# A change to a kernel

A Trainium2 kernel in raw Bass. Each change is traced through the code before it is run; then its result is given, and at the end why.

## The inputs

From the reference program:

~~~python
D_MODEL = 2048
BATCH = 1
SEQ = 512
DEPTH = 1
DEC_BATCH = 8
DEC_SEQ = 1
PAST_LEN = 2048
PAGE_SIZE = 128
HEAD_DIM = 128
N_HEADS = D_MODEL // HEAD_DIM
N_KV_HEADS = 4
KV_GROUP = N_HEADS // N_KV_HEADS
ATT_WIDTH = N_HEADS * HEAD_DIM
KV_WIDTH = N_KV_HEADS * HEAD_DIM
IDX_HEADS = 16
IDX_DIM = 128
IDX_SCALE = (IDX_HEADS * IDX_DIM) ** -0.5
TOPK_MAX = 256
Q_BLOCK = 128
POOL_WINDOWS = (2, 4, 8, 16)
POOL_GROUPS = 4
POOL_WIDTH = D_MODEL // 2
POOL_GROUP_DIM = POOL_WIDTH // POOL_GROUPS
POOL_STATE = max(POOL_WINDOWS) - 1
ROPE_THETA = 10000.0
EPS = 1e-6
IN_SIZES = (ATT_WIDTH, KV_WIDTH, KV_WIDTH, IDX_HEADS * IDX_DIM, IDX_DIM, IDX_HEADS,
            ATT_WIDTH, POOL_WIDTH, POOL_WIDTH, D_MODEL, D_MODEL)
IN_WIDTH = sum(IN_SIZES)
kernel_name = 'dsa_pool_gated_hybrid_step'
_drawn_inputs = setup_inputs
def setup_inputs(seed: int = 0) -> dict:
    key = jax.random.key(seed)
    ks = jax.random.split(key, 20)
    f = jnp.float32
    n_pages = PAST_LEN // PAGE_SIZE
    n_used = DEC_BATCH * n_pages
    n_pool = n_used + max(n_used // 4, 1)
    def nrm(k, shape, s):
        return jax.random.normal(k, shape, f) * s
    page_table = jax.random.permutation(ks[8], n_pool)[:n_used].reshape(DEC_BATCH, n_pages).astype(jnp.int32)
    return {
        'x_prompt': nrm(ks[0], (BATCH, SEQ, D_MODEL), 1.0),
        'x_sample': nrm(ks[1], (DEC_BATCH, DEC_SEQ, D_MODEL), 1.0),
        'c_prompt': nrm(ks[2], (BATCH, D_MODEL), 1.0),
        'c_sample': nrm(ks[3], (DEC_BATCH, D_MODEL), 1.0),
        'cache_k': nrm(ks[4], (DEPTH, n_pool, PAGE_SIZE, N_KV_HEADS, HEAD_DIM), 1.0),
        'cache_v': nrm(ks[5], (DEPTH, n_pool, PAGE_SIZE, N_KV_HEADS, HEAD_DIM), 1.0),
        'cache_kidx': nrm(ks[6], (DEPTH, n_pool, PAGE_SIZE, IDX_DIM), 1.0),
        'state_pool': nrm(ks[7], (DEPTH, DEC_BATCH, POOL_STATE, POOL_WIDTH), 1.0),
        'page_table': page_table,
        'g_norm': 1.0 + nrm(ks[9], (DEPTH, D_MODEL), 0.01),
        'w_ada': nrm(ks[10], (DEPTH, D_MODEL, 3 * D_MODEL), 0.5 * D_MODEL ** -0.5),
        'b_ada': nrm(ks[11], (DEPTH, 3 * D_MODEL), 0.01),
        'w_in': nrm(ks[12], (DEPTH, D_MODEL, IN_WIDTH), D_MODEL ** -0.5),
        'w_pool': nrm(ks[13], (DEPTH, POOL_GROUPS, POOL_GROUP_DIM, POOL_GROUP_DIM), POOL_GROUP_DIM ** -0.5),
        's_pool': 1.0 + nrm(ks[14], (DEPTH, POOL_WIDTH), 0.1),
        'w_a_proj': nrm(ks[15], (DEPTH, ATT_WIDTH, D_MODEL), ATT_WIDTH ** -0.5),
        'w_b_proj': nrm(ks[16], (DEPTH, POOL_WIDTH, D_MODEL), POOL_WIDTH ** -0.5),
        'w_out': nrm(ks[17], (DEPTH, D_MODEL, D_MODEL), D_MODEL ** -0.5),
        'g_final': 1.0 + nrm(ks[18], (D_MODEL,), 0.01),
    }
def setup_inputs(seed=0):
    import zlib
    import numpy as np
    out = dict(_drawn_inputs(seed))
    spreads = {}
    factors = {'g_norm': 5.916, 'b_ada': 4.969, 'g_final': 5.658}
    for name, (base, spread) in spreads.items():
        noise = np.random.default_rng([zlib.crc32(name.encode()), seed]).standard_normal(out[name].shape)
        drawn = base * np.exp(spread * noise) if base else spread * noise
        out[name] = __import__('jax').numpy.asarray(drawn.astype(out[name].dtype))
    for name, factor in factors.items():
        out[name] = (out[name] * factor).astype(out[name].dtype)
    return out
~~~

## The kernel

This version passes the check below. Parts that the changes do not touch are left out, as marked.

~~~python
from contextlib import ExitStack
import numpy as np
import concourse.bass as bass
import concourse.mybir as mybir
F32 = mybir.dt.float32
F32R = mybir.dt.float32r
BF16 = mybir.dt.bfloat16
U32 = mybir.dt.uint32
I32 = mybir.dt.int32
ALU = mybir.AluOpType
ACT = mybir.ActivationFunctionType
AX = mybir.AxisListType
P = 128
D = 2048
KT = D // P
SEQ = 512
NB = 8
TOK = SEQ + NB
HALF = TOK // 2
HEADS = 16
KVH = 4
# ... lines 22 to 29 left out
ATT_SCALE = P ** -0.5
IDX_SCALE = (HEADS * P) ** -0.5
MASKED = -1e30
TAKEN = -3e38
# ... lines 34 to 45 stand in the diff
S_AT = [(0, 0), (1, 0), (0, 128), (2, 0)]
PT_AT = {(qb, kb): sum(4 - k for k in range(kb)) + qb - kb for kb in range(4) for qb in range(kb, 4)}
class Chain:
    def __init__(self, eng, sem):
        self.eng, self.sem, self.base, self.k, self.per = eng, sem, 0, 0, None
    def count(self, ins):
        ins.then_inc(self.sem, 1)
        self.k += 1
    def step(self, ins):
        self.count(ins)
        self.eng.wait_ge(self.sem, self.at + self.k)
    at = 0
    def enter(self, i, first, per):
        self.base += self.k
        self.at = self.base + (i - first) * per
# ... lines 61 to 64 left out
        self.at, self.k = self.base, 0
ROW_GROUPS = (slice(0, 5, 4), slice(1, 2, 1), slice(2, 3, 1), slice(3, 4, 1))
def build(nc, t, out):
    ctx = ExitStack()
    sem_of = {}
    def sem(name):
        if name not in sem_of:
            sem_of[name] = ctx.enter_context(nc.semaphore(name))
        return sem_of[name]
    BASE = 16512
    def at(name, off, shape, dt=F32):
        size = int(np.prod(shape[1:])) * (2 if dt == BF16 else 4)
        assert off + size <= 229368 - BASE, (name, off, size)
        return nc.alloc_sbuf_tensor_at(name, shape, dt, offset=BASE + off)
# ... lines 79 to 84 left out
    A0 = 115712
# ... lines 86 to 92 stand in the diff
    xs = at("xs", A1, [NB, D])
    scoreS = at("scoreS", A1, [NB, PAST + 8])
    ys = at("ys", A1, [NB, D])
# ... lines 96 to 106 stand in the diff
    rows_cs = at("rows_cs", TAIL + 1664, [P, P])
    rows_cp = at("rows_cp", TAIL + 2176, [16, P])
    rows_b = at("rows_b", TAIL + 2688, [48, P])
    rows_gs = at("rows_gs", TAIL + 3200, [24, P])
# ... lines 111 to 116 left out
    qiT = [at(f"qiT{p}", A3 + 24672 + 2080 * p, [P, TOK]) for p in range(2)]
# ... lines 118 to 144 left out
    big1 = at("big1", A2, [P, KT, TOK])
    big2 = at("big2", A2 + 33280, [P, KT, TOK])
# ... lines 147 to 156 left out
    Z = A2 + 66560
# ... lines 158 to 162 left out
    ptf = at("ptf", TAIL + 2816, [NB, PAGES])
    pti = at("pti", TAIL + 2880, [NB, PAGES], I32)
    ksel = at("ksel", Z + 5216, [P, 2, 512])
# ... lines 166 to 176 stand in the diff
    gate_s = at("gate_s", A2 + 41472, [NB, D])
    gfin = at("gfin", A2 + 49664, [P, D])
    xch = at("xch", A2 + 57856, [P, 4, 512])
    sq_dump = at("sq_dump", Z + 8192, [P, 512])
    ssq = at("ssq", Z + 10240, [P, 5, 4])
# ... lines 182 to 187 left out
    mxq = misc[:, 88:92]
    nmq = misc[:, 92:96]
    sumq = misc[:, 96:100]
    rq = misc[:, 100:104]
    wiq = misc[:, 104:152]
    rcnt = misc[:, 152:216]
    own8 = misc[:, 216:224]
    wiD = misc[:, 224:232]
    sel8 = misc[0:16, 414:478]
    cT = misc[:, 240:384].rearrange("p (t b) -> p t b", b=9)
    newton = misc[:, 384:392]
# ... lines 199 to 204 stand in the diff
    ps = ctx.enter_context(nc.psum_tensor("ps", [P, 4, 512], F32))
    accv = [a[:, :, 0:HALF] for a in acc]
    modT = [acc[g % 2][:, 1, 128:200].rearrange("p (m t b) -> p m t b", m=2, b=9) for g in range(4)]
    xsT = acc[0][:, 1, 0:128].rearrange("p (t b) -> p t b", b=NB)
# ... lines 209 to 215 stand in the diff
    acc_free = [sem(f"acc_free{p}") for p in range(2)]
    S = sem
    w_in, w_ada, w_a, w_b, w_out = (t[n][0] for n in ("w_in", "w_ada", "w_a_proj", "w_b_proj", "w_out"))
    def cols(w, c):
        return w[:, bass.ds(c, P)].rearrange("(k p) n -> p k n", p=P)
    def quarter(w, kq, c):
        return w[kq * 512:(kq + 1) * 512, bass.ds(c, 512)].rearrange("(k p) n -> p k n", p=P)
    def halves(ap):
        return ap.rearrange("p (a n) -> p a n", a=2)
    block = ctx.enter_context(nc.Block())
    @block.sync
    def _(sp):
        def load(q, p, src, first=False):
            if not first:
                sp.wait_ge(lo_ready[p], q)
            k, n = src.shape[1], src.shape[2]
            dst = raw[p][:, 0:k * n].rearrange("p (k n) -> p k n", n=n)
            sp.dma_start(dst, src).then_inc(raw_landed[p], 16)
        def load_ada(u):
            if RING_USE[u]:
# ... lines 236 to 242 stand in the diff
                         (ident[:], t["k_ident"]),
                         (rows_b[:], t["b_ada"].rearrange("b (t p) -> (b t) p", p=P)),
                         (rows_gs[0:16, :], t["g_norm"].rearrange("b (t p) -> (b t) p", p=P)),
# ... lines 246 to 259 stand in the diff
            if u == ADA_UNITS - 4:
                sp.wait_ge(S("ring_done"), RING_LAST[0] + 1)
                load(Q_A, 0, cols(w_in, C_WI), first=True)
            if u == 1:
                sp.dma_start(xs[:], t["x_sample"].rearrange("b s d -> (b s) d")).then_inc(S("xs_landed"), 16)
# ... lines 265 to 273 stand in the diff
        sp.dma_start(cosT[:], t["k_cos"]).then_inc(S("rope_landed"), 16)
        sp.dma_start(sinT[:], t["k_sin"]).then_inc(S("rope_landed"), 16)
        with sp.Fori(0, 8) as i:
# ... lines 277 to 321 left out
        load(Q_F1, 1, cols(w_in, C_MA + P))
        with sp.Fori(1, 8) as i:
            load(Q_F1 + i, 0, cols(w_in, C_MA + 256 * i))
# ... lines 325 to 345 stand in the diff
                     ).then_inc(S("g_landed"), 16)
# ... lines 347 to 361 left out
    def _(pool):
# ... lines 363 to 367 left out
        pool.wait_ge(S("ring_done"), RING_LAST[4] + 1)
# ... lines 369 to 440 left out
    def _(act):
        def hi(q, p, first=False, n=2048):
            act.wait_ge(raw_landed[p], 16 * (q + 1))
            if not first:
                act.wait_ge(unit_done[p], q)
            nc.scalar.copy(whi[p][:, 0:n], raw[p][:, 0:n]).then_inc(hi_ready[p], 1)
        def root(n, c, summed, count):
# ... lines 448 to 454 stand in the diff
            act.wait_ge(S(f"x_landed{i}") if i < 4 else S("xs_landed"), 16)
            done = 0 if i == 4 else i + 1
            if done:
                act.wait_ge(S("ss_ready"), done)
            nc.scalar.activation(square_dump[0:n, :], x, ACT.Square, accum_out=ss[0:n, i:i + 1]
                                 ).then_inc(S("ss_ready"), 1)
            if i == 4:
                act.wait_ge(S("eps_ready"), 1)
            root(n, slice(i, i + 1), S("ss_ready"), done + 1)
        def x_columns(i):
            act.wait_ge(S("xT_done"), i + 1)
            for j in range(2):
                last = nc.scalar.copy(H[:, 4 * j:4 * j + 4, i * P:(i + 1) * P],
                                      ps[:, j, :].rearrange("p (k n) -> p k n", n=P))
# ... lines 469 to 477 stand in the diff
                nc.scalar.copy(act_hi[:, k, :], H[:, k, :]).then_inc(S("act_hi_ready"), 1)
# ... lines 479 to 500 stand in the diff
        def relu_scores(h, first=False):
# ... lines 502 to 512 left out
        relu_scores(0, first=True)
# ... lines 514 to 543 left out
        def body_c(h, first=False):
# ... lines 545 to 555 left out
            for b in range(4):
                bank, c = S_AT[b]
                w = (b + 1) * P
                last = nc.scalar.activation(prob[:, OFF[b]:OFF[b] + w], ps[:, bank, c:c + w], ACT.Exp,
                                            bias=nmq[:, b:b + 1], scale=ATT_SCALE, accum_out=sumq[:, b:b + 1])
# ... lines 561 to 565 left out
        body_c(0, first=True)
# ... lines 567 to 572 left out
        for g in range(4):
# ... lines 574 to 579 left out
            for j in range(2):
                act.wait_ge(unit_done[j], q + 2)
                if g or j:
                    act.wait_ge(S("pg_ready"), 2 * g + j)
                nc.scalar.activation(halves(e_back[:]), accv[j], ACT.Exp, scale=-1.0).then_inc(S("egb_ready"), 1)
                hi(q + 2, j)
                act.wait_ge(S("pg_ready"), 2 * g + j + 1)
                nc.scalar.copy(pool_hi[:, 2 * g + j, :], s_back[:]).then_inc(S("pool_hi_ready"), 1)
        act.wait_ge(S("pg_ready"), 8)
        def merge_b(j, first=False, n=1024):
# ... lines 590 to 593 left out
            nc.scalar.activation(halves(e_back[:]), accv[0], ACT.Exp, scale=-1.0).then_inc(acc_free[0], 1)
            hi(q + 1, 1, n=n)
        merge_b(0, first=True)
        with act.Fori(1, KT - 1) as j:
            merge_b(j)
# ... lines 599 to 605 stand in the diff
            for hf in range(2):
                act.dma_start(dst[:, hf, :], new[b:b + 1, :].broadcast_to([P, 512])).then_inc(landed, 16)
        for n in range(2 * (Q_F2 - Q_F1) + 1):
            if n == 3:
                act.wait_ge(S("out_front"), 6 * 16)
# ... lines 611 to 618 stand in the diff
                for k in range(8):
                    att_high(k)
            if n:
# ... lines 622 to 625 left out
                nc.scalar.activation(halves(e_back[:]), accv[p], ACT.Exp, scale=-1.0).then_inc(acc_free[p], 1)
            if 0 <= n - 5 < NB:
                act.wait_ge(S("sa_T"), n - 4)
                nc.scalar.copy(kselT[:, 0:2, :].rearrange("p a n -> p (a n)"), ps[:, 0, :]).then_inc(S("sa_ka"), 1)
                if n - 4 < NB:
                    new_rows(ksel, out["k_s"], n - 4, S("ksel_new"))
                if n > 5:
                    act.wait_ge(S("sa_pv"), n - 5)
# ... lines 634 to 640 left out
        act.wait_ge(unit_done[1], Q_G)
# ... lines 642 to 647 left out
        nc.scalar.copy(sm[:, :, 0:NB], big2[:, :, SEQ:TOK]).then_inc(S("sm_hi_ready"), 1)
        def out_squares(c, first=False, final=False):
# ... lines 650 to 654 left out
            for n, i in enumerate(order):
# ... lines 656 to 663 left out
                nc.scalar.activation(sq_dump[0:parts, :], src, ACT.Square,
                                     accum_out=ssq[0:parts, i, bass.ds(c, 1)]).then_inc(S("ssy_ready"), 1)
                if final and i:
                    norm_group(n - 1)
        def norm_group(g):
            rows = ROW_GROUPS[g]
            root(P, rows, S("ssy_sum"), g + 1)
            act.wait_ge(S("rstd_ready"), g + 1)
# ... lines 672 to 678 stand in the diff
        out_squares(3, final=True)
    @block.vector
    def _(dve):
        v = nc.vector
        chain = Chain(dve, sem("dve_chain"))
        step = chain.step
        def inverse_root(n, c, count):
            var, root, tmp = ss[0:n, c], rstd[0:n, c], newton[0:n, c]
            dve.wait_ge(S("root_ready"), count)
            step(v.tensor_scalar(var, var, 1.0 / D, EPS, ALU.mult, ALU.add))
            step(v.reciprocal(root, root))
            step(v.tensor_tensor(tmp, root, root, ALU.mult))
            step(v.tensor_tensor(tmp, tmp, var, ALU.mult))
# ... lines 692 to 699 stand in the diff
        step(last)
        pg = pgf[:].rearrange("p n b -> p (n b)")
        step(v.scalar_tensor_tensor(pg, pg, 32.0, lane.broadcast_to([P, 4 * NB]), ALU.mult, ALU.add))
        v.tensor_copy(pgr[:], pg).then_inc(S("pgr_ready"), 1)
        dve.wait_ge(S("rows_T"), 1)
# ... lines 705 to 711 stand in the diff
            step(inverse_root(P, slice(i, i + 1), i + 2))
            v.tensor_scalar(x_tok[:, i, :], x_tok[:, i, :], rstd[:, i:i + 1], None, ALU.mult
                            ).then_inc(S("xhat_ready"), 1)
        def x_columns(i):
            dve.wait_ge(S("xT_done"), i + 1)
            for j in range(2, 4):
# ... lines 718 to 735 stand in the diff
        dve.wait_ge(S("xT_dve"), 4)
# ... lines 737 to 740 left out
        def modulate(g):
# ... lines 742 to 744 left out
            dve.wait_ge(S("mod_T"), 2 * g + 2)
# ... lines 746 to 767 left out
        def rope(q, p, fills, dst, ready, ready_n):
# ... lines 769 to 773 left out
            dve.wait_ge(acc_free[p], fills + 1)
            v.tensor_tensor(dst, dst, swp[:], ALU.add).then_inc(ready, 1)
            dve.wait_ge(ready, ready_n)
        dve.wait_ge(unit_done[0], Q_A + 1)
        v.tensor_scalar(halves(wiT[:]), accv[0][0:HEADS], IDX_SCALE, None, ALU.mult).then_inc(acc_free[0], 1)
# ... lines 779 to 784 left out
        def add_scores(h, first=False):
# ... lines 786 to 793 left out
        def index_query(i, p, first=False):
            h = 2 * i + p
            if not first:
# ... lines 797 to 803 stand in the diff
        v.tensor_tensor(wiD, ps[:, 3, 48:56], own8, ALU.mult).then_inc(S("wiD_ready"), 1)
# ... lines 805 to 807 left out
        index_query(0, 1, first=True)
        add_scores(0, first=True)
# ... lines 810 to 868 left out
        def body_c(h, first=False):
            q = Q_C + h
# ... lines 871 to 877 stand in the diff
                pt_copy(h)
            step(v.max_index(idx8[:], max8[0:NB], a))
            chain.count(v.tensor_copy(idxS[:, bass.ds(8 * h, 8)], idx8[:]))
# ... lines 881 to 886 left out
            v.tensor_tensor(halves(silu_ga[:, h, :]), accv[1], halves(ebuf[:]), ALU.mult).then_inc(acc_free[1], 1)
            dve.wait_ge(acc_free[1], N_C + h + 1)
            v.tensor_copy(sgaS[:, h, :], silu_ga[:, h, SEQ:TOK]).then_inc(S("sga_ready"), 1)
# ... lines 890 to 896 left out
            v.tensor_scalar(nmq, mxq, -ATT_SCALE, None, ALU.mult).then_inc(S("nm_ready"), 1)
# ... lines 898 to 904 left out
        body_c(0, first=True)
# ... lines 906 to 968 left out
        with dve.Fori(0, KT) as j:
# ... lines 970 to 979 left out
            dve.wait_ge(unit_done[1], Q_E + j + 1)
            v.tensor_tensor(halves(big2[:, j, :]), accv[1], halves(s_back[:]), ALU.mult).then_inc(acc_free[1], 1)
# ... lines 982 to 996 left out
        def att_low(k):
            dve.wait_ge(S("att_hi_ready"), k + 1)
            v.tensor_tensor(act_lo[:, k, 0:SEQ], att_stage[k % STAGES][:], act_hi[:, k, 0:SEQ].bitcast(F32), ALU.subtract)
            v.tensor_tensor(act_lo[:, k, SEQ:TOK], attS[:, k, :], act_hi[:, k, SEQ:TOK].bitcast(F32), ALU.subtract
                            ).then_inc(S("att_split"), 1)
        for n in range(2 * (Q_F2 - Q_F1) + 1):
# ... lines 1003 to 1014 stand in the diff
            if n:
                i, p = (n - 1) // 2, (n - 1) % 2
                dve.wait_ge(acc_free[p], N_F1 + i + 1)
                step(v.tensor_scalar(e_back[:], e_back[:], 1.0, None, ALU.add))
                v.reciprocal(big1[:, n - 1, :], e_back[:]).then_inc(S("sma_ready"), 1)
# ... lines 1020 to 1024 left out
                v.tensor_copy(r[5], r[3]).then_inc(S("rowf_ready"), 1)
# ... lines 1026 to 1052 stand in the diff
                            ).then_inc(S("m_split"), 1)
# ... lines 1054 to 1061 stand in the diff
            v.tensor_tensor(y, ps[:, i, :], gate_p[:, bass.ds(512 * c, 512)], ALU.mult).then_inc(S("y_free"), 1)
            dve.wait_ge(S("y_free"), 4 * c + i + 1)
            v.tensor_tensor(y, y, xch[:, i, :], ALU.add).then_inc(S("y_added"), 1)
        def sample_halves(c, done, count):
            dve.wait_ge(done, count)
            v.tensor_copy(srow[:], acc[0][0:16, 0, :]).then_inc(S("srow_ready"), 1)
        def sample_rows(c):
# ... lines 1069 to 1071 left out
            v.tensor_tensor(y, y, srow[0:NB, :], ALU.add).then_inc(S("ys_added"), 1)
# ... lines 1073 to 1118 left out
    def _(pe):
        mm = nc.tensor.matmul
        def tile(q, p, fills, kt=KT, hi_=act_hi, lo_=act_lo, parts=None, free=True, between=None,
                 early=None):
            if free:
                pe.wait_ge(acc_free[p], fills)
            if early is None:
                pe.wait_ge(lo_ready[p], q + 1)
            else:
                pe.wait_ge(S("lo_early"), early)
            for k in range(kt):
                if early is not None and k == 8:
                    pe.wait_ge(lo_ready[p], q + 1)
                if parts is not None:
                    pe.wait_ge(parts, k + 1)
                wh, wl = whi[p][:, k * P:(k + 1) * P], wlo[p][:, k * P:(k + 1) * P]
                for n, (w, x) in enumerate(((wh, hi_), (wh, lo_), (wl, hi_))):
                    for a in range(2):
                        last = mm(acc[p][:, a, 0:HALF], w, x[:, k, a * HALF:(a + 1) * HALF],
                                  start=(k == 0 and n == 0), stop=(k == kt - 1 and n == 2))
                if k == kt - 1:
                    last.then_inc(unit_done[p], 1)
                if between is not None and k % 4 == 3:
# ... lines 1142 to 1182 stand in the diff
                if i:
                    pe.wait_ge(S("xT_act"), i)
                    pe.wait_ge(S("xT_dve"), i)
# ... lines 1186 to 1192 stand in the diff
        def score(h, p):
# ... lines 1194 to 1255 left out
        for j in range(8):
            if j >= 6:
                pe.wait_ge(S("kv_ready"), j - 1)
            tile(Q_B + j // 2, j % 2, N_B + j // 2, free=j < 6,
                 between=(lambda s: chunk_stages(4 * j - 4 + s)) if j else None)
# ... lines 1261 to 1264 left out
        tile(Q_C, 0, N_C, between=lambda s: chunk_stages(CHUNKS - 4 + s))
# ... lines 1266 to 1275 left out
        for kv in range(KVH):
            tr(ps[0:NB, 0, kv * P:(kv + 1) * P], kT[:, kv, SEQ:TOK], ident[:])
        for kv in range(KVH):
# ... lines 1279 to 1364 left out
        def keys_T(b):
            pe.wait_ge(S("ksel_landed"), 32 * (b + 1))
            for kv in range(KVH):
                for hf in range(2):
                    last = tr(ps[:, kv // 2, (kv % 2) * 256 + hf * P:(kv % 2) * 256 + (hf + 1) * P],
                              ksel[:, hf, kv * P:(kv + 1) * P], ident[:])
            last.then_inc(S("sa_T"), 1)
        def sample_logits(b):
# ... lines 1373 to 1398 stand in the diff
            if part == 1 and 0 <= n - 6 < NB:
                sample_prob_T(n - 6)
            if part == 2 and 0 <= n - 6 < NB:
# ... lines 1402 to 1416 stand in the diff
        def out_chunk(c, first=False, final=False):
# ... lines 1418 to 1423 left out
            for kq, i in products:
# ... lines 1425 to 1427 left out
                if kq == 0:
# ... lines 1429 to 1432 left out
                    elif i in (0, 4):
                        pe.wait_ge(acc_free[0], N_G)
                        pe.wait_ge(S("attS_ready"), NB)
# ... lines 1436 to 1459 left out
        out_chunk(0, first=True)
# ... lines 1461 to 1471 left out
def shape_constants():
# ... lines 1473 to 1480 left out
    return {
        "k_cos": np.concatenate([cos, cos]), "k_sin": np.concatenate([sin, -sin]),
        "k_ident": np.eye(P, dtype=np.float32), "k_sel": sel,
# ... lines 1484 to 1489 stand in the diff
def kernel(**inputs):
# ... lines 1491 to 1501 left out
~~~

## The check

Each version is built for the chip and then run in the instruction-level simulator with its race detector on. The run must end, and the outputs must be finite and agree with the reference within bounds. A version can fail by a data race, a semaphore race, a deadlock, NaN or inf, wrong values, a read of memory that it has not written, or a refusal by the build. The simulator fills memory that was never written with NaN and refuses most reads of bytes that still belong to an earlier tile. The race detector takes semaphore waits and drains, with what follows from them, as order. Queue order serves between TensorE's matmuls and transposes, except in the row-tile case below; on another engine it does not order a compute instruction's write after an earlier compute instruction's read, whatever the distance. It also counts as data races, when nothing orders them, two engines on one PSUM bank and 32-partition quadrant, reads included; two matmuls from different row tiles of one tiling mode into one bank and quadrant; and two Pool instructions in which different Q7 cores both read or both write the same 16 partitions, the cores being counted from each operand's start partition. A wait on an engine's compute instruction covers its earlier compute instructions. Most reads of SBUF or PSUM bytes last written under another tensor's name are refused, padding included.

## Change 1, to the kernel above

~~~diff
--- before.py
+++ after.py
@@ -34,12 +34,14 @@
 C_Q, C_K, C_V, C_QI, C_KI, C_WI = 0, 2048, 2560, 3072, 5120, 5248
 C_GA, C_U, C_GB, C_MA, C_MB = 5264, 7312, 8336, 9360, 11408
 CHUNKS = 4 * NB
-ADA_CHUNKS = [8, 9, 10, 11, 4, 0, 5, 1, 6, 2, 7, 3]
+ADA_CHUNKS = [4, 0, 5, 1, 6, 2, 7, 3]
 RING = 6
 ADA_UNITS = 4 * len(ADA_CHUNKS)
 RING_AT = [u % RING if u < ADA_UNITS - 6 else (1, 3, 5)[u % 3] for u in range(ADA_UNITS)]
 RING_USE = [RING_AT[:u].count(RING_AT[u]) for u in range(ADA_UNITS)]
 RING_LAST = [max(u for u in range(ADA_UNITS) if RING_AT[u] == i) for i in range(RING)]
+STAGES = 8
+STAGE_ADA = [RING_AT.count(i) for i in range(STAGES)]
 Q_A, Q_B, Q_C, Q_D, Q_E, Q_F1, Q_F2, Q_G, Q_END = 0, 9, 13, 29, 37, 53, 61, 69, 77
 N_A, N_B, N_C, N_D, N_E, N_F1, N_F2, N_G = 0, 9, 11, 27, 35, 51, 59, 67
 OFF = [0, 128, 384, 768, 1280]
@@ -86,7 +88,7 @@
     ident = at("ident", A0, [P, P])
     identb = at("identb", A0 + 512, [P, P], BF16)
     misc = at("misc", A0 + 768, [P, 512])
-    qSm = at("qSm", A0 + 2816, [P, NB, KVH, HEADS])
+    qSm = at("qSm", A0 + 2816, [P, 528])
     sgaS = at("sgaS", A0 + 5376, [P, HEADS, NB])
     attS = at("attS", A0 + 5888, [P, HEADS, NB])
     A1 = A0 + 6400
@@ -96,11 +98,10 @@
     A2 = A1 + 8256
     TAIL = A2 + 78336
     ring = [at(f"ring{i}", 66560 + 8192 * i, [P, 2048]) for i in range(RING)]
-    gate_bias = at("gate_bias", 1024, [NB + 1, D])
-    gate_rows = at("gate_rows", 9216, [NB + 1, D])
     x_tok = at("x_tok", A2 + 8192, [P, 4, D])
     H = at("H", A2 + 40960, [P, KT, TOK])
-    modb = [at(f"modb{c}", A2 + 74240 + 2048 * c, [NB + 1, 512]) for c in range(2)]
+    modb = [at(f"modb{c}", A2 + 74240 + 2048 * c, [P, 512]) for c in range(2)]
+    cWide = at("cWide", A2, [P, KT, 32])
     mA = at("mA", TAIL, [P, KT, 9])
     mB = at("mB", TAIL + 576, [P, KT, 9])
     tri = at("tri", TAIL + 1152, [P, P])
@@ -166,11 +167,15 @@
     vsel = at("vsel", Z + 9312, [P, 2, 512])
     rowf = at("rowf", A1, [NB, 6, 256])
     kselT = at("kselT", A1, [P, KVH, 256])
-    pS = at("pS", A1 + 4096, [HEADS, 256])
-    pST = at("pST", A1 + 5120, [P, 2, HEADS])
-    STAGES = 8
+    pS = at("pS", A1 + 4096, [P, 256])
+    pST = at("pST", A1 + 5120, [P, 64])
+    oS = at("oS", A1 + 5376, [P, P])
     att_stage = [at(f"att_stage{s}", Z + 5216 + 2048 * s if s < 4 else A1 + 2048 * (s - 4), [P, SEQ])
                  for s in range(STAGES)]
+    gate_wide = at("gate_wide", Z, [P, KT, 32])
+    gate_part = at("gate_part", Z + 2048, [P, 512])
+    gate_unit = [at("gate_unit0", Z + 5216, [P, 2048]), at("gate_unit1", A1, [P, 2048])]
+    gate_row = at("gate_row", TAIL + 1664, [NB + 1, 512])
     yrow = at("yrow", A2, [P, 4, D])
     sm = at("sm", Z, [P, KT, P], F32R)
     gate_p = at("gate_p", A2 + 33280, [P, D])
@@ -199,6 +204,7 @@
     max8 = misc[:, 392:400]
     eps = misc[:, 400:401]
     lane = misc[:, 403:404]
+    sum4 = misc[:, 404:413]
     qiS_rows = qiS[:].rearrange("p (r x) -> p r x", x=144)[:, :, 0:P].rearrange("p r (j c) -> p r j c", c=32)
     vS = misc[:, 480:512].rearrange("p (k b) -> p k b", b=NB)
     acc = [ctx.enter_context(nc.psum_tensor(f"acc{p}", [P, 2, 512], F32)) for p in range(2)]
@@ -209,7 +215,7 @@
     att_dram = nc.dram_tensor("att_dram", (HEADS, P, SEQ), F32).ap()
     gate_dram = nc.dram_tensor("gate_dram", (NB + 1, D), F32).ap()
     raw_landed = [sem(f"raw_landed{p}") for p in range(2)]
-    ring_landed = [sem(f"ring_landed{i}") for i in range(RING)]
+    stage_landed = [sem(f"stage_landed{i}") for i in range(STAGES)]
     hi_ready = [sem(f"hi_ready{p}") for p in range(2)]
     lo_ready = [sem(f"lo_ready{p}") for p in range(2)]
     unit_done = [sem(f"unit_done{p}") for p in range(2)]
@@ -236,7 +242,7 @@
                 former = max(v for v in range(u) if RING_AT[v] == RING_AT[u])
                 sp.wait_ge(S("ring_done"), former + 1)
             sp.dma_start(ring[RING_AT[u]][:].rearrange("p (k n) -> p k n", n=512),
-                         quarter(w_ada, u % 4, 512 * ADA_CHUNKS[u // 4])).then_inc(ring_landed[RING_AT[u]], 16)
+                         quarter(w_ada, u % 4, 512 * ADA_CHUNKS[u // 4])).then_inc(stage_landed[RING_AT[u]], 16)
         for n, (dst, src) in enumerate((
                          (rows_cs[:], t["c_sample"].rearrange("b (t p) -> (b t) p", p=P)),
                          (rows_cp[:], t["c_prompt"].rearrange("b (t p) -> (b t) p", p=P)),
@@ -246,14 +252,12 @@
                          (rows_gs[16:24, :], t["s_pool"].rearrange("b (t p) -> (b t) p", p=P)),
                          (sel8, t["k_sel"]),
                          (rcnt, t["k_rcnt"]), (tri[:], t["k_tri"]), (lane, t["k_lane"]),
-                         (own8, t["k_own"]))):
+                         (own8, t["k_own"]), (sum4, t["k_sum4"]))):
             sp.dma_start(dst, src).then_inc(S("tables_landed"), 16)
             if n == 2:
                 load_ada(0)
         sp.dma_start(pgi[:], t["page_table"].rearrange("(o b) n -> o b n", o=1).broadcast_to([P, NB, PAGES])
                      ).then_inc(S("pages_landed"), 16)
-        sp.dma_start(gate_bias[:], t["b_ada"][0:1, 2 * D:3 * D].broadcast_to([NB + 1, D])
-                     ).then_inc(S("gate_bias_landed"), 16)
         for u in range(ADA_UNITS):
             if u >= 1:
                 load_ada(u)
@@ -265,9 +269,6 @@
             if 2 <= u < 6:
                 i = u - 2
                 sp.dma_start(x_tok[:, i, :], t["x_prompt"][0, i * P:(i + 1) * P, :]).then_inc(S(f"x_landed{i}"), 16)
-            if u == 24:
-                sp.wait_ge(S("gate_rows_ready"), 4)
-                sp.dma_start(gate_dram, gate_rows[:]).then_inc(S("gate_stored"), 16)
         sp.wait_ge(S("ring_done"), RING_LAST[1] + 1)
         load(Q_A, 1, cols(w_in, C_KI), first=True)
         sp.wait_ge(S("xT_act"), 4)
@@ -325,21 +326,44 @@
             load(Q_F1 + i, 1, cols(w_in, C_MA + 256 * i + P))
         load(Q_F2, 0, cols(w_a, 0))
         load(Q_F2, 1, cols(w_a, P))
-        sp.wait_ge(S("sa_pv"), NB)
+        sp.wait_ge(S("sa_oT"), NB)
         for k in range(KT):
             if k >= STAGES:
                 sp.wait_ge(S("att_split"), k - STAGES + 1)
-            sp.dma_start(att_stage[k % STAGES][:], att_dram[k]).then_inc(S(f"att_landed{k % STAGES}"), 16)
-        with sp.Fori(1, 8) as i:
-            load(Q_F2 + i, 0, cols(w_a, 256 * i))
-            load(Q_F2 + i, 1, cols(w_a, 256 * i + P))
-        sp.wait_ge(S("att_split"), KT)
-        sp.dma_start(ys[:], t["x_sample"].rearrange("b s d -> (b s) d")).then_inc(S("xs2_landed"), 16)
+            sp.dma_start(att_stage[k % STAGES][:], att_dram[k]).then_inc(stage_landed[k % STAGES], 16)
+        def load_gate_bias(c):
+            if c:
+                sp.wait_ge(S("gate_stored"), 16 * c)
+            sp.dma_start(gate_row[:], t["b_ada"][0:1, 2 * D + 512 * c:2 * D + 512 * (c + 1)].broadcast_to([NB + 1, 512])
+                         ).then_inc(S("gate_bias_landed"), 16)
+        def load_gate_unit(u):
+            if u >= 2:
+                sp.wait_ge(S("gate_used"), u - 1)
+            sp.dma_start(gate_unit[u % 2][:].rearrange("p (k n) -> p k n", n=512),
+                         quarter(w_ada, u % 4, 2 * D + 512 * (u // 4))).then_inc(S(f"gate_landed{u % 2}"), 16)
+        for n in range(2, 2 * 8):
+            load(Q_F2 + n // 2, n % 2, cols(w_a, P * n))
+            if n == 4:
+                sp.wait_ge(S("att_split"), KT)
+                load_gate_bias(0)
+            c, part = divmod(n - 4, 3)
+            if n >= 4 and part < 2:
+                load_gate_unit(4 * c + 2 * part)
+                load_gate_unit(4 * c + 2 * part + 1)
+            if n >= 7 and part == 0:
+                sp.wait_ge(S("gate_row_ready"), c)
+                sp.dma_start(gate_dram[:, 512 * (c - 1):512 * c], gate_row[:]).then_inc(S("gate_stored"), 16)
+                load_gate_bias(c)
         for kq in range(2):
             load(Q_G, kq, quarter(w_out, kq, 0))
+        sp.wait_ge(S("gate_used"), 16)
+        sp.dma_start(ys[:], t["x_sample"].rearrange("b s d -> (b s) d")).then_inc(S("g_landed"), 16)
+        sp.wait_ge(S("gate_row_ready"), 4)
+        sp.dma_start(gate_dram[:, 512 * 3:512 * 4], gate_row[:]).then_inc(S("gate_stored"), 16)
         for kq in range(2, 4):
             load(Q_G + 1, kq - 2, quarter(w_out, kq, 0))
         sp.wait_ge(S("sm_ready"), 1)
+        sp.wait_ge(S("gate_stored"), 4 * 16)
         sp.dma_start(gate_p[:], gate_dram[0:1, :].broadcast_to([P, D])).then_inc(S("g_landed"), 16)
         sp.dma_start(gate_s[:], gate_dram[1:NB + 1, :]).then_inc(S("g_landed"), 16)
         sp.dma_start(gfin[:], t["g_final"].rearrange("(o d) -> o d", o=1).broadcast_to([P, D])
@@ -448,7 +472,7 @@
             act.wait_ge(summed, count)
             nc.scalar.activation(rstd[0:n, c], ss[0:n, c], ACT.Sqrt, bias=eps[0:n, :],
                                  scale=1.0 / D).then_inc(S("root_ready"), 1)
-        act.wait_ge(S("tables_landed"), 11 * 16)
+        act.wait_ge(S("tables_landed"), 12 * 16)
         nc.scalar.copy(identb[:], ident[:]).then_inc(S("identb_ready"), 1)
         def squares(i):
             n, x = (P, x_tok[:, i, :]) if i < 4 else (NB, xs[:])
@@ -469,9 +493,9 @@
             last.then_inc(S("xT_act"), 1)
         def mod_rows(c):
             act.wait_ge(S("ring_done"), 4 * (c + 1))
-            if c >= 6:
-                act.wait_ge(S("mod_T"), c - 5)
-            nc.scalar.copy(modb[c % 2][:], acc[c % 2][0:NB + 1, 0, :]).then_inc(S("mod_rows"), 1)
+            if c >= 2:
+                act.wait_ge(S("mod_T"), c - 1)
+            nc.scalar.copy(modb[c % 2][:], acc[c % 2][:, 0, :]).then_inc(S("mod_rows"), 1)
         def act_high(g):
             for k in range(4 * g, 4 * g + 4):
                 act.wait_ge(S("H_ready"), k + 1)
@@ -479,22 +503,25 @@
         squares(4)
         squares(0)
         squares(1)
+        mod_rows(0)
+        squares(2)
+        mod_rows(1)
         x_columns(0)
-        squares(2)
+        squares(3)
+        mod_rows(2)
         x_columns(1)
-        squares(3)
+        mod_rows(3)
         x_columns(2)
         mod_rows(4)
         x_columns(3)
+        act_high(0)
         mod_rows(5)
-        act.wait_ge(S("gate_stored"), 16)
-        for g in range(1, 4):
-            mod_rows(4 + 2 * g)
-            if g == 3:
-                act.wait_ge(S("ring_done"), RING_LAST[2] + 1)
-                hi(Q_A, 0, first=True)
-            mod_rows(5 + 2 * g)
-            act_high(g - 1)
+        act_high(1)
+        mod_rows(6)
+        act.wait_ge(S("ring_done"), RING_LAST[2] + 1)
+        hi(Q_A, 0, first=True)
+        mod_rows(7)
+        act_high(2)
         act.wait_ge(S("ring_done"), RING_LAST[3] + 1)
         hi(Q_A, 1, first=True)
         act_high(3)
@@ -599,7 +626,7 @@
         merge_b(KT - 1, n=2048)
         act.wait_ge(S("smb_ready"), KT)
         def att_high(k):
-            act.wait_ge(S(f"att_landed{k % STAGES}"), 16 * (k // STAGES + 1))
+            act.wait_ge(stage_landed[k % STAGES], 16 * (STAGE_ADA[k % STAGES] + k // STAGES + 1))
             nc.scalar.copy(act_hi[:, k, 0:SEQ], att_stage[k % STAGES][:])
             nc.scalar.copy(act_hi[:, k, SEQ:TOK], attS[:, k, :]).then_inc(S("att_hi_ready"), 1)
         def new_rows(dst, new, b, landed):
@@ -611,8 +638,8 @@
                 new_rows(ksel, out["k_s"], 0, S("ksel_new"))
             if 0 <= n - 6 < NB:
                 act.wait_ge(S("sa_nm"), n - 5)
-                nc.scalar.activation(pS[:], ps[0:HEADS, 2, 0:256], ACT.Exp, bias=nmq[0:HEADS, 0:1], scale=ATT_SCALE,
-                                     accum_out=sumq[0:HEADS, 0:1]).then_inc(S("sa_exp"), 1)
+                nc.scalar.activation(pS[:], ps[:, 2, 0:256], ACT.Exp, bias=nmq[:, 0:1], scale=ATT_SCALE,
+                                     accum_out=sumq[:, 0:1]).then_inc(S("sa_exp"), 1)
             if n == 2 * (Q_F2 - Q_F1):
                 act.wait_ge(unit_done[1], Q_F2)
                 act.wait_ge(S("attS_ready"), NB)
@@ -672,7 +699,7 @@
             for i in range(rows.start, rows.stop, rows.step):
                 y, parts = (yrow[:, i, 0:1024], P) if i < 4 else (ys[:, 0:1024], NB)
                 nc.scalar.activation(y, y, ACT.Copy, scale=rstd[0:parts, i:i + 1]).then_inc(S("y_scaled"), 1)
-        act.wait_ge(S("ssq_zero"), 1)
+        act.wait_ge(S("sm_zero"), 2)
         out_squares(0, first=True)
         with act.Fori(1, 3) as c:
             out_squares(c)
@@ -692,8 +719,9 @@
             step(v.tensor_scalar(tmp, tmp, -0.5, 1.5, ALU.mult, ALU.add))
             return v.tensor_tensor(root, root, tmp, ALU.mult)
         v.memset(eps, EPS).then_inc(S("eps_ready"), 1)
+        step(v.memset(cWide[:], 0.0))
         dve.wait_ge(S("pages_landed"), 16)
-        dve.wait_ge(S("tables_landed"), 11 * 16)
+        dve.wait_ge(S("tables_landed"), 12 * 16)
         for i in range(4):
             g = slice(32 * i, 32 * i + 32)
             last = v.tensor_copy(pgf[g], pgi[g, :, i::4].rearrange("p b n -> p n b"))
@@ -705,7 +733,8 @@
         v.tensor_copy(cT[:, :, 1:9], ps[:, 0, 0:128].rearrange("p (b t) -> p t b", b=NB))
         v.tensor_copy(bT, ps[:, 1, 16:64])
         v.tensor_copy(misc[:, 48:72], ps[:, 1, 64:88])
-        v.tensor_copy(cT[:, :, 0], ps[:, 1, 0:16]).then_inc(S("cT_ready"), 1)
+        step(v.tensor_copy(cT[:, :, 0], ps[:, 1, 0:16]))
+        v.tensor_copy(cWide[:, :, 0:NB + 1], cT).then_inc(S("cT_ready"), 1)
         step(inverse_root(NB, slice(4, 5), 1))
         v.tensor_scalar(xs[:], xs[:], rstd[0:NB, 4:5], None, ALU.mult).then_inc(S("xs_ready"), 1)
         def x_hat(i):
@@ -718,18 +747,12 @@
                 last = v.tensor_copy(H[:, 4 * j:4 * j + 4, i * P:(i + 1) * P],
                                      ps[:, j, :].rearrange("p (k n) -> p k n", n=P))
             last.then_inc(S("xT_dve"), 1)
-        def gate_row(c):
-            dve.wait_ge(S("ring_done"), 4 * (c + 1))
-            v.tensor_tensor(gate_rows[:, 512 * c:512 * (c + 1)], acc[c % 2][0:NB + 1, 0, :],
-                            gate_bias[:, 512 * c:512 * (c + 1)], ALU.add).then_inc(S("gate_rows_ready"), 1)
-        dve.wait_ge(S("gate_bias_landed"), 16)
         x_hat(0)
-        gate_row(0)
         dve.wait_ge(S("xs_T"), 1)
-        step(v.tensor_copy(H[:, :, SEQ:TOK], xsT))
+        v.tensor_copy(H[:, :, SEQ:TOK], xsT).then_inc(S("xs_ready"), 1)
+        dve.wait_ge(S("xs_ready"), 2)
         for i in range(1, 4):
             x_hat(i)
-            gate_row(i)
             x_columns(i - 1)
         x_columns(3)
         dve.wait_ge(S("xT_act"), 4)
@@ -797,7 +820,7 @@
                 dve.wait_ge(S("idx_mm"), h - 1)
             rope(Q_A + 1 + i, p, N_A + 1 + i, qiT[p][:], S("qi_ready"), h + 1)
             v.tensor_copy(qiS_rows[:, :, :, bass.ds(h, 1)],
-                          qiT[p][:, SEQ:TOK].rearrange("p (r j) -> p r j", j=4).unsqueeze(3)).then_inc(S("qiS_done"), 1)
+                          qiT[p][:, SEQ:TOK].rearrange("p (r j) -> p r j", j=4).unsqueeze(3))
         index_query(0, 0, first=True)
         dve.wait_ge(S("ki_T"), 1)
         v.tensor_copy(wiq, ps[:, 3, 0:48])
@@ -871,7 +894,7 @@
             rope(q, 0, N_C + h, qT[:], S("q_ready"), h + 1)
             kv = h // 4
             a = scoreS[:, 0:PAST + 1]
-            chain.count(v.tensor_copy(qSm[:].rearrange("p b k h -> p b (k h)")[:, :, bass.ds(kv * HEADS + h, 1)],
+            chain.count(v.tensor_copy(qSm[:, 0:512].rearrange("p (b x) -> p b x", x=64)[:, :, bass.ds(kv * 12 + h, 1)],
                                       qT[:, SEQ:TOK].unsqueeze(2)))
             step(v.max(max8[0:NB], a))
             if not first:
@@ -1003,12 +1026,11 @@
             if 0 <= n - 6 < NB:
                 b = n - 6
                 dve.wait_ge(S("sa_qk"), b + 1)
-                step(v.reduce_max(mxq[0:HEADS, 0:1], ps[0:HEADS, 2, 0:256], AX.X))
-                v.tensor_scalar(nmq[0:HEADS, 0:1], mxq[0:HEADS, 0:1], -ATT_SCALE, None, ALU.mult
-                                ).then_inc(S("sa_nm"), 1)
+                step(v.reduce_max(mxq[:, 0:1], ps[:, 2, 0:256], AX.X))
+                v.tensor_scalar(nmq[:, 0:1], mxq[:, 0:1], -ATT_SCALE, None, ALU.mult).then_inc(S("sa_nm"), 1)
                 dve.wait_ge(S("sa_exp"), b + 1)
-                step(v.reciprocal(rq[0:HEADS, 0:1], sumq[0:HEADS, 0:1]))
-                v.tensor_scalar(pS[:], pS[:], rq[0:HEADS, 0:1], None, ALU.mult).then_inc(S("sa_prob"), 1)
+                step(v.reciprocal(rq[:, 0:1], sumq[:, 0:1]))
+                v.tensor_scalar(pS[:], pS[:], rq[:, 0:1], None, ALU.mult).then_inc(S("sa_prob"), 1)
             if n == 2 * (Q_F2 - Q_F1):
                 for k in range(KT):
                     att_low(k)
@@ -1026,27 +1048,43 @@
             if n == 4:
                 dve.wait_ge(S("rowf_T"), 1)
                 v.tensor_copy(rowT[:].rearrange("p a b -> p (a b)"), ps[:, 3, 0:2 * NB]).then_inc(S("rows_ready"), 1)
+                step(v.memset(pST[:], 0.0))
             if 0 <= n - 6 < NB:
                 dve.wait_ge(S("sa_pT"), b + 1)
-                v.tensor_copy(pST[:].rearrange("p a h -> p (a h)"), ps[:, 2, 256:256 + 2 * HEADS]
-                              ).then_inc(S("sa_pst"), 1)
+                v.tensor_copy(pST[:, 0:32].rearrange("p (k g) -> p k g", g=4),
+                              ps[:, 2, 256:512].rearrange("p (k x) -> p k x", x=32)[:, :, 0:4]).then_inc(S("sa_pst"), 1)
                 dve.wait_ge(S("sa_pv"), b + 1)
-                v.tensor_tensor(attS[:, :, b], ps[:, 3, 64:64 + HEADS], sgaS[:, :, b], ALU.mult
-                                ).then_inc(S("attS_ready"), 1)
+                v.tensor_copy(oS[:], ps[:, 3, 64:192]).then_inc(S("sa_o"), 1)
             if 0 <= n - 5 < NB:
                 dve.wait_ge(S("sa_T"), n - 4)
                 v.tensor_copy(kselT[:, 2:4, :].rearrange("p a n -> p (a n)"), ps[:, 1, :]).then_inc(S("sa_kd"), 1)
+            if 0 <= n - 6 < NB:
+                dve.wait_ge(S("sa_oT"), b + 1)
+                v.tensor_tensor(attS[:, :, b].rearrange("p (k g) -> p k g", g=4),
+                                ps[:, 3, 256:384].rearrange("p (k x) -> p k x", x=32)[:, :, 0:4],
+                                sgaS[:, :, b].rearrange("p (k g) -> p k g", g=4), ALU.mult).then_inc(S("attS_ready"), 1)
         dve.wait_ge(S("att_split"), KT)
         dve.wait_ge(S("sma_ready"), KT)
+        step(v.memset(gate_wide[:], 0.0))
+        v.tensor_copy(gate_wide[:, :, 0:NB + 1], cT).then_inc(S("gate_wide_ready"), 1)
+        for j in range(KT):
+            i, p = j // 2, j % 2
+            dve.wait_ge(unit_done[p], Q_F2 + i + 1)
+            v.tensor_tensor(halves(big1[:, j, :]), accv[p], halves(big1[:, j, :]), ALU.mult).then_inc(acc_free[p], 1)
+            dve.wait_ge(acc_free[p], N_F2 + i + 1)
+            v.tensor_tensor(big2[:, j, :], big1[:, j, :], big2[:, j, :], ALU.add).then_inc(S("m_ready"), 1)
+            c, part = divmod(j - 3, 3)
+            if j >= 3 and part == 1 and c < 4:
+                dve.wait_ge(S("gate_used"), 4 * c + 4)
+                if c:
+                    dve.wait_ge(S("gate_summed"), c)
+                v.tensor_copy(gate_part[:], ps[:, 0, :]).then_inc(S("gate_part_ready"), 1)
+            if j >= 3 and part == 2 and c < 4:
+                dve.wait_ge(S("gate_summed"), c + 1)
+                dve.wait_ge(S("gate_bias_landed"), 16 * (c + 1))
+                v.tensor_tensor(gate_row[:], ps[0:NB + 1, 1, :], gate_row[:], ALU.add).then_inc(S("gate_row_ready"), 1)
         v.memset(sm[:].bitcast(F32), 0.0).then_inc(S("sm_zero"), 1)
-        v.memset(ssq[:], 0.0).then_inc(S("ssq_zero"), 1)
-        with dve.Fori(0, 8) as i:
-            for p in range(2):
-                j = 2 * i + p
-                dve.wait_ge(unit_done[p], Q_F2 + i + 1)
-                v.tensor_tensor(halves(big1[:, j, :]), accv[p], halves(big1[:, j, :]), ALU.mult).then_inc(acc_free[p], 1)
-                dve.wait_ge(acc_free[p], N_F2 + i + 1)
-                v.tensor_tensor(big2[:, j, :], big1[:, j, :], big2[:, j, :], ALU.add).then_inc(S("m_ready"), 1)
+        v.memset(ssq[:], 0.0).then_inc(S("sm_zero"), 1)
         for k in range(KT):
             dve.wait_ge(S("m_hi_ready"), k + 1)
             v.tensor_tensor(act_lo[:, k, :], big2[:, k, :], act_hi[:, k, :].bitcast(F32), ALU.subtract
@@ -1054,8 +1092,7 @@
         dve.wait_ge(S("sm_hi_ready"), 1)
         v.tensor_tensor(sm[:, :, NB:2 * NB], big2[:, :, SEQ:TOK], sm[:, :, 0:NB].bitcast(F32), ALU.subtract
                         ).then_inc(S("sm_ready"), 1)
-        dve.wait_ge(S("g_landed"), 48)
-        dve.wait_ge(S("xs2_landed"), 16)
+        dve.wait_ge(S("g_landed"), 64)
         def out_rows(c, i, done, count):
             dve.wait_ge(done, count)
             y = yrow[:, i, bass.ds(512 * c, 512)]
@@ -1142,41 +1179,38 @@
                     between(k // 4)
         def cond_chunk(c):
             for u in range(4 * c, 4 * c + 4):
-                pe.wait_ge(ring_landed[RING_AT[u]], 16 * (RING_USE[u] + 1))
+                pe.wait_ge(stage_landed[RING_AT[u]], 16 * (RING_USE[u] + 1))
                 for k in range(4):
-                    last = mm(acc[c % 2][0:NB + 1, 0, :], cT[:, 4 * (u % 4) + k, :],
+                    last = mm(acc[c % 2][32 * k:32 * k + 32, 0, :], cWide[:, 4 * (u % 4) + k, :],
                               ring[RING_AT[u]][:, k * 512:(k + 1) * 512],
-                              start=(u % 4 == 0 and k == 0), stop=(u % 4 == 3 and k == 3))
+                              start=(u % 4 == 0), stop=(u % 4 == 3))
                 last.then_inc(S("ring_done"), 1)
         tr = nc.tensor.transpose
-        pe.wait_ge(S("tables_landed"), 11 * 16)
+        pe.wait_ge(S("tables_landed"), 12 * 16)
         tr(ps[:, 0, 0:128], rows_cs[:], ident[:])
         tr(ps[:, 1, 0:16], rows_cp[:], ident[0:16, 0:16])
         tr(ps[:, 1, 16:64], rows_b[:], ident[0:48, 0:48])
         tr(ps[:, 1, 64:88], rows_gs[:], ident[0:24, 0:24]).then_inc(S("rows_T"), 1)
         pe.wait_ge(S("cT_ready"), 1)
         def mod_columns(c):
-            pe.wait_ge(S("mod_rows"), c - 3)
+            pe.wait_ge(S("mod_rows"), c + 1)
+            if c == 0:
+                pe.wait_ge(S("xs_ready"), 2)
             part, g = divmod(ADA_CHUNKS[c], 4)
             if g >= 2:
                 pe.wait_ge(S("H_ready"), 4 * g - 7)
             for m in range(4):
-                last = tr(modT[g][:, part, m, :], modb[c % 2][:, m * P:(m + 1) * P],
-                          ident[0:NB + 1, 0:NB + 1])
+                last = mm(modT[g][:, part, m, :], modb[c % 2][:, m * P:(m + 1) * P], sum4, start=True, stop=True)
             last.then_inc(S("mod_T"), 1)
         for n in range(len(ADA_CHUNKS)):
-            if 2 <= n < 6:
-                pe.wait_ge(S("gate_rows_ready"), n - 1)
-            elif n >= 6:
-                pe.wait_ge(S("mod_rows"), n - 5)
+            if n >= 2:
+                pe.wait_ge(S("mod_rows"), n - 1)
             cond_chunk(n)
             if n == 0:
                 pe.wait_ge(S("xs_ready"), 1)
                 for k in range(KT):
                     last = tr(xsT[:, k, :], xs[:, k * P:(k + 1) * P], ident[0:NB, 0:NB])
                 last.then_inc(S("xs_T"), 1)
-            if n >= 5:
-                mod_columns(n - 1)
             if n in (1, 2, 3, 4):
                 i = n - 1
                 pe.wait_ge(S("xhat_ready"), i + 1)
@@ -1186,7 +1220,9 @@
                 for k in range(KT):
                     last = tr(ps[:, k // 4, (k % 4) * P:(k % 4 + 1) * P], x_tok[:, i, k * P:(k + 1) * P], ident[:])
                 last.then_inc(S("xT_done"), 1)
-        mod_columns(11)
+            if n:
+                mod_columns(n - 1)
+        mod_columns(7)
         pe.wait_ge(S("H_ready"), 9)
         tile(Q_A, 0, N_A, parts=S("act_lo_ready"), free=False)
         tile(Q_A, 1, N_A, free=False)
@@ -1373,26 +1409,30 @@
             pe.wait_ge(S("sa_ka"), b + 1)
             pe.wait_ge(S("sa_kd"), b + 1)
             for kv in range(KVH):
-                last = mm(ps[0:HEADS, 2, 0:256], qSm[:, b, kv, :], kselT[:, kv, :], start=(kv == 0), stop=(kv == 3))
+                last = mm(ps[32 * kv:32 * kv + 32, 2, 0:256], qSm[:, 64 * b + 16 * kv:64 * b + 16 * kv + 32],
+                          kselT[:, kv, :], start=True, stop=True)
             last.then_inc(S("sa_qk"), 1)
         def sample_prob_T(b):
             pe.wait_ge(S("sa_prob"), b + 1)
             for hf in range(2):
-                last = tr(ps[:, 2, 256 + hf * HEADS:256 + (hf + 1) * HEADS], pS[:, hf * P:(hf + 1) * P],
-                          ident[0:HEADS, 0:HEADS])
+                last = tr(ps[:, 2, 256 + hf * P:256 + (hf + 1) * P], pS[:, hf * P:(hf + 1) * P], ident[:])
             last.then_inc(S("sa_pT"), 1)
         def sample_values(b):
             pe.wait_ge(S("sa_pst"), b + 1)
             pe.wait_ge(S("vsel_landed"), 32 * (b + 1))
             if b:
+                pe.wait_ge(S("sa_o"), b)
                 pe.wait_ge(S("attS_ready"), b)
             else:
                 pe.wait_ge(S("rows_ready"), 1)
-            for kv in range(KVH):
-                for hf in range(2):
-                    last = mm(ps[:, 3, 64 + 4 * kv:68 + 4 * kv], vsel[:, hf, kv * P:(kv + 1) * P],
-                              pST[:, hf, 4 * kv:4 * kv + 4], start=(hf == 0), stop=(hf == 1))
+            for hf in range(2):
+                for kv in range(KVH):
+                    last = mm(ps[32 * kv:32 * kv + 32, 3, 64:192], pST[:, 16 * hf + 4 * kv:16 * hf + 4 * kv + 32],
+                              vsel[:, hf, kv * P:(kv + 1) * P], start=(hf == 0), stop=(hf == 1))
             last.then_inc(S("sa_pv"), 1)
+        def sample_columns(b):
+            pe.wait_ge(S("sa_o"), b + 1)
+            tr(ps[:, 3, 256:384], oS[:], ident[:]).then_inc(S("sa_oT"), 1)
         def sample_steps(n, part):
             if part == 0 and n == 4:
                 row_numbers()
@@ -1402,15 +1442,38 @@
                 sample_values(n - 6)
             if part == 2 and 0 <= n - 5 < NB:
                 keys_T(n - 5)
+            if part == 3 and 0 <= n - 6 < NB:
+                sample_columns(n - 6)
             if part == 3 and 0 <= n - 5 < NB:
                 sample_logits(n - 5)
         for n in range(2 * (Q_F2 - Q_F1)):
             tile(Q_F1 + n // 2, n % 2, N_F1 + n // 2, between=lambda part: sample_steps(n, part))
+        def gate_product(u):
+            pe.wait_ge(S(f"gate_landed{u % 2}"), 16 * (u // 2 + 1))
+            if u == 0:
+                pe.wait_ge(S("gate_wide_ready"), 1)
+            elif u % 4 == 0:
+                pe.wait_ge(S("gate_part_ready"), u // 4)
+            for k in range(4):
+                last = mm(ps[32 * k:32 * k + 32, 0, :], gate_wide[:, 4 * (u % 4) + k, :],
+                          gate_unit[u % 2][:, k * 512:(k + 1) * 512], start=(u % 4 == 0), stop=(u % 4 == 3))
+            last.then_inc(S("gate_used"), 1)
+        def gate_sum(c):
+            pe.wait_ge(S("gate_part_ready"), c + 1)
+            if c:
+                pe.wait_ge(S("gate_row_ready"), c)
+            mm(ps[0:NB + 1, 1, :], sum4, gate_part[:], start=True, stop=True).then_inc(S("gate_summed"), 1)
+        def gate_steps(n, quarter_done):
+            c, part = divmod(n - 3, 3)
+            if n < 3 or c >= 4:
+                return
+            if part < 2 and quarter_done in (1, 3):
+                gate_product(4 * c + 2 * part + quarter_done // 2)
+            if part == 2 and quarter_done == 1:
+                gate_sum(c)
         tile(Q_F2, 0, N_F2, parts=S("att_split"))
-        tile(Q_F2, 1, N_F2)
-        with pe.Fori(1, 8) as i:
-            tile(Q_F2 + i, 0, N_F2 + i)
-            tile(Q_F2 + i, 1, N_F2 + i)
+        for n in range(1, 2 * 8):
+            tile(Q_F2 + n // 2, n % 2, N_F2 + n // 2, between=lambda part: gate_steps(n, part))
         def sample_sum(c):
             pe.wait_ge(S("srow_ready"), c + 1)
             mm(acc[0][0:64, 1, :], sel8, srow[:], start=True, stop=True).then_inc(S("srow_mm"), 1)
@@ -1484,6 +1547,7 @@
         "k_rcnt": np.ascontiguousarray(np.broadcast_to((1.0 / cnt).astype(np.float32).reshape(1, 64), (P, 64))),
         "k_own": np.array([[float(r // 32 == b % 4 and r % 32 // 16 == b // 4) for b in range(NB)] for r in range(P)],
                           np.float32),
+        "k_sum4": np.array([[float(r % 32 == b) for b in range(NB + 1)] for r in range(P)], np.float32),
         "k_lane": (np.arange(P) % 32).astype(np.float32).reshape(P, 1),
         "k_tri": np.where(np.arange(P)[None, :] > np.arange(P)[:, None], np.float32(MASKED), np.float32(0.0)),
     }
~~~

### Trace

1. Hunks in order.
 - Constants: `ADA_CHUNKS` drops to 8 chunks; new `STAGE_ADA`.
 - Layout: `qSm` [P,528], `modb` on 128 partitions, `cWide` at A2; `pS`, `pST`, `oS`; `gate_wide`, `gate_part`, `gate_unit`, `gate_row`; `sum4` in misc 404:413; `stage_landed`.
 - SP: one more table; early gate loads and store removed; gate bias, gate units and stores interleaved with F2; `ys` load moved; `g_landed` becomes 64.
 - ACT: tables 12*16, new `mod_rows` order, sample exp on 128 rows, `sm_zero` 2.
 - DVE: `cWide` fill, `gate_row` work moved to F2, `qiS_done` increment dropped, new `qSm` index, `oS`, `sa_o`, `sa_oT`, F2 unrolled, sm/ssq memsets after it.
 - PE: four column groups in `cond_chunk`, `sum4` matmuls, sample matmuls by quadrant, gate products and sums inside F2.
 - Constants: `k_sum4`.

2. Ring. ADA_UNITS=32. Units 0..25 use u%6; 26..31 use 5,1,3,5,1,3. RING_LAST = 24,30,20,31,22,29. `STAGE_ADA` counts these uses, 0 for stages 6 and 7. Is `att_high` early? It waits 16*(STAGE_ADA+k//8+1) on a semaphore whose ring increments all came first, so the value names exactly its own load. Closed.

3. `cond_chunk`: outputs [32k:32k+32, 0, :], K=128, M=32. Does `start` at k=1 clear group k=0? The Trainium skill (PSUM page) puts the zero region at bank times written quadrants, so each k clears only its own. All four quadrants are written, since `cWide` has 32 columns with 9..31 zeroed by `step(v.memset(cWide[:], 0.0))`. The copy from `cT` follows a `step` on the last `cT` write. `sum4` has ones at r%32==b, so the four partial sums meet in 9 columns. There is one row tile throughout, so no row-tile conflict.

4. Does startup hang?
 - PE n=1: chunk 1, x transposes 0, then `mod_columns(0)` needs mod_rows 1 and xs_ready 2.
 - ACT gives mod_rows(0) after squares(1); DVE gives xs_ready 2 after xs_T, from n=0.
 - Middle, n=4: needs mod_rows 3, then xT_act 3; ACT has done mod_rows(3) (mod_T 2) and x_columns(2).
 - n=5: `mod_columns(4)` has g=2 and needs H_ready 1 and mod_rows 5; mod_rows(4) precedes x_columns(3) and `act_high(0)`, and modulate needs mod_T 2.
 - n=7: mod_rows(7) follows hi(Q_A,0), whose raw load SP issues at u=28 after ring_done 25. That unit lies in chunk 6, already loaded.
 No cycle.

5. Bank reuse in startup. Chunk n waits mod_rows n-1, the read of chunk n-2. `modb[c%2]` is rewritten after mod_T c-1, the read of c-2. xsT shares acc[0] bank 1 with modT[0]; xs_ready 2 closes that. Tile Q_A follows mod_columns(7) and mod_rows 8.

6. Memory of the wider tensors. H ends at A2+74240, the two modb end at A2+78336 = TAIL. qSm takes 2112 of 2560 bytes. TAIL is 208704; `gate_row` ends at 212416, under 212856. sum4 stops at 413, sel8 starts at 414. cWide covers A2..A2+2048, below x_tok. Where `square_dump` and `cosT` sit is in left-out lines, and so is the qSm memset; no fault is visible on the printed lines.

7. Sample attention. Index kv*12+h = 16kv+g. Read 64b+16kv..+32; last 448+48+32=528. Row 32kv+g holds the right logits; other rows hold finite unused ones. Transposes give columns 32kv+g per half; pST column 16hf+4kv+g. Last read ends 16+12+32=60 of 64, and columns 32.. are memset. The memset follows rowf_T, so rowf's readers are finished. The values land at row 32kv+g, and after the oS transpose the view picks columns 0:4 of each 32. Heads match.

8. Bank conflicts there? Bank 2: logits for b+1 follow values(b), which waited sa_pst, while exp was read before sa_prob. Bank 3: columns(b) waits sa_o b+1, and values(b+1) waits sa_o and attS_ready b+1. Rewriting pS follows sa_qk, a PE increment after the earlier transposes; rewriting oS follows sa_pv, after the earlier oS transpose. ATT loads over oS wait sa_oT 8. Each reuse has its wait.

9. Gate in F2, first trip. SP n=4 waits att_split 16, loads bias 0 and units 0,1 over att_stage. PE tile 3 multiplies 0,1; tile 4 multiplies 2,3; DVE j=4 waits gate_used 4, copies bank 0; tile 5 sums; DVE j=5 adds. SP n=7 waits gate_row_ready 1, stores, reloads. Could tile 6 starve? Its weights were loaded at n=6 and row 0 needs only tile 5. It runs.

10. Last trip. SP n=13: weights of tile 13, units 12,13, gate_row_ready 3 (j=11, after tile 11); tile 12 uses the units. Tile 13 multiplies units 14,15; j=13 waits 16; tile 14 sums; j=14 waits bias 64, supplied by loads at n=4,7,10,13. Stores: n=7,10,13 and the final one make 64. g_landed: ys, gate_p, gate_s, gfin = 64. Counts agree.

11. Gate hazards. Product 4 waits gate_part_ready 1 before rewriting bank 0; gate_sum(c) waits gate_row_ready c before bank 1; gate_part rewrite waits gate_summed c. Unit u waits gate_used u-1, the reader of u-2. The sm memset at Z overlaps gate_wide, gate_part and unit 0; DVE has waited gate_summed 4, behind all products on PE. `ys` over unit 1 waits gate_used 16. The store of gate_row is complete before the bias reload through gate_stored.

12. Dropped `qiS_done`: no printed wait names it; any hidden wait cannot be judged. `sm_zero` at 2 replaces ssq_zero with both increments on DVE in order.

13. Forecast: the traced counts, quadrants and reuse waits agree. The riskiest new access is the sm memset over the gate operands, held by `dve.wait_ge(S("gate_summed"), c + 1)` at c=3. What remains is cWide at A2 beside unseen layout lines, a possible race only. A pass is expected.

Verdict before the run: it passes the check (chance of passing: 77 in 100).

### Result

The version passed the check. It also gave the right result on a Trainium2 chip.

## Why change 1 passed

A near version failed with a data race:

~~~text
PsumBankConflict: PSUM bank conflict (core 0): PE WRITE(acc0) and the earlier DVE READ(acc0) both use PSUM bank 1, partitions 0-31, and nothing orders them: the earlier instruction is DVE instruction #28 and engine PE is only synchronized with DVE instructions through #27.
Prior Instruction I-1980 : DVE TensorCopy wait:S[xs_T]>=1 out=[dt.float32@H_74_set+512:[[8320, 128], [520, 16], [1, 8]]] in=[dt.float32@acc0_set+512:[[1024, 128], [1, 128]]]  update:S[dve_chain]++1
[cut]
~~~

From that version to this one:

~~~diff
--- before.py
+++ after.py
@@ -750,5 +750,6 @@
         x_hat(0)
         dve.wait_ge(S("xs_T"), 1)
-        step(v.tensor_copy(H[:, :, SEQ:TOK], xsT))
+        v.tensor_copy(H[:, :, SEQ:TOK], xsT).then_inc(S("xs_ready"), 1)
+        dve.wait_ge(S("xs_ready"), 2)
         for i in range(1, 4):
             x_hat(i)
@@ -1194,4 +1195,6 @@
         def mod_columns(c):
             pe.wait_ge(S("mod_rows"), c + 1)
+            if c == 0:
+                pe.wait_ge(S("xs_ready"), 2)
             part, g = divmod(ADA_CHUNKS[c], 4)
             if g >= 2:
~~~

The tightest place is bank 1 of `acc[0]`. `xsT` occupies `acc[0][:, 1, 0:128]` and `modT[0]` occupies `acc[0][:, 1, 128:200]`: different columns, same bank and quadrants. DVE empties `xsT` into `H[:, :, SEQ:TOK]`. `mod_columns(0)`, now called at n=1, writes `modT[0]` from PE.

The copy carries `then_inc(S("xs_ready"), 1)`, which makes the count 2. PE executes `pe.wait_ge(S("xs_ready"), 2)` when `c == 0`, so the read ends before the matmul starts.

The near version used `step(v.tensor_copy(H[:, :, SEQ:TOK], xsT))`. Its increment goes to `dve_chain`, which orders only DVE. PE's last DVE wait before `mod_columns(0)` was `xhat_ready` 1, before the copy. The message matches: PE was synchronized through DVE instruction #27, and the conflicting read is #28.

The kernel before the change had that same `step` copy. There `mod_columns` began at n=5, after PE's `xT_dve` waits, whose first increment DVE makes after the copy.

The deciding rule is in the message and in the Trainium skill's PSUM page: two engines must not touch one bank and quadrant at the same time, even at disjoint columns. The page measures this on trn2. The passing version also gave the right result on the chip; the near version's chip behaviour is not run.

The trace in hindsight. The forecast was right. Step 5 decided it: it saw that `xsT` shares `acc[0]` bank 1 with `modT[0]` and named `xs_ready` 2 as the closing wait, though without tracing what PE would otherwise have waited on. Recounted and correct are the ring ends 24, 30, 20, 31, 22, 29; the 528 columns of `qSm`; the `gate_row` end at 212416; the gate counts of 16 products, four bias loads and four stores; and `g_landed` 64. Step 6, on `cWide` beside unseen layout lines and on the `qSm` fill, and step 12, on hidden `qiS_done` waits, rested on left-out lines. The pass settles both for the simulator's check.

To carry over. When a change moves a PE write earlier into a PSUM bank that another engine still drains, check that a wait PE has executed by then covers that read. A later wait, or one that only the reading engine makes, does not order the write, and disjoint columns do not help.
